# A change to a kernel

A Trainium2 kernel in Tile. Each change is traced through the code before it is run; then its result is given, and at the end why.

## The inputs

From the reference program:

~~~python
D_MODEL = 1024
BATCH = 1
SEQ = 256
DEPTH = 2
CHUNK = 64
Q_BLOCK = 128
N_MEM = 256
EPS = 1e-6
NEG_INF = -1e30
ROPE_THETA = 500000.0
RET_THETA = 10000.0
RET_HEADS = 4
RET_DK = 64
RET_DV = 128
MLA_HEADS = 8
MLA_Q_RANK = 256
MLA_KV_RANK = 128
MLA_NOPE = 64
MLA_ROPE = 32
MLA_DV = 64
DIFF_HEADS = 4
DIFF_HD = 64
DIFF_ROT = DIFF_HD // 4
N_BRANCH = 3
BRANCH_WIDTH = 512
CROSS_HEADS = 4
CROSS_HD = D_MODEL // CROSS_HEADS
D_FF = 2816
IN_SPLITS = (
    RET_HEADS * RET_DK,
    RET_HEADS * RET_DK,
    RET_HEADS * RET_DV,
    RET_HEADS * RET_DV,
    MLA_Q_RANK,
    MLA_KV_RANK + MLA_ROPE,
    2 * DIFF_HEADS * DIFF_HD,
    2 * DIFF_HEADS * DIFF_HD,
    2 * DIFF_HEADS * DIFF_HD,
    N_BRANCH * D_MODEL,
)
IN_WIDTH = sum(IN_SPLITS)
D_MIX = D_MODEL
SB_HEAD_DIM = 64
SB_HEADS = (D_MIX // 2) // SB_HEAD_DIM
SB_WIDTH = SB_HEADS * SB_HEAD_DIM
SB_BLOCK = 128
GLA_HEADS = 4
GLA_DV = (D_MIX // 2) // GLA_HEADS
GLA_DK = GLA_DV // 2
GLA_RANK = 16
N_GROUPS = 4
def setup_inputs(seed=0):
    out = dict(first_inputs(seed))
    for name, value in second_inputs(seed + 1).items():
        if name != "x":
            out[name + "_2"] = value
    return out
def setup_inputs(seed=0):
    import zlib
    import numpy as np
    out = dict(_drawn_inputs(seed))
    spreads = {}
    factors = {'mla_q_norm': 6.889,
     'mla_kv_norm': 3.339,
     'b_ada_2': 3.95,
     'norm_mix_2': 8.0,
     'norm_ffn_2': 8.0,
     'b_gk_2': 8.0,
     'q_gain_2': 8.0,
     'k_gain_2': 8.0,
     'gla_gain_2': 8.0,
     'b_router_grp_2': 8.0,
     'b_router_exp_2': 8.0}
    for name, (base, spread) in spreads.items():
        noise = np.random.default_rng([zlib.crc32(name.encode()), seed]).standard_normal(out[name].shape)
        drawn = base * np.exp(spread * noise) if base else spread * noise
        out[name] = __import__('jax').numpy.asarray(drawn.astype(out[name].dtype))
    for name, factor in factors.items():
        out[name] = (out[name] * factor).astype(out[name].dtype)
    return out
~~~

## The kernel

This version passes the check below. Parts that the changes do not touch are left out, as marked.

~~~python
import math
from collections import deque
from contextlib import ExitStack
import numpy as np
import concourse.bacc as bacc
import concourse.bass as bass
import concourse.tile as tile
from concourse import mybir
F32 = mybir.dt.float32
F32R = mybir.dt.float32r
BF16 = mybir.dt.bfloat16
I32 = mybir.dt.int32
AF = mybir.ActivationFunctionType
ALU = mybir.AluOpType
AX = mybir.AxisListType
PSUM = bass.MemoryType.PSUM
D = 1024
T = 256
DEPTH = 2
D_FF = 2816
NFB = D_FF // 256
EPS = 1e-6
NEG = -1e30
CHUNK = 64
MAGIC = 12582912.0
RET_H, MLA_H, DIFF_H, CROSS_H = 4, 8, 4, 4
ROPE_SETS = ((64, 10000.0), (32, 500000.0), (16, 500000.0))
HALVES = tuple(d // 2 for d, _ in ROPE_SETS)
NROPE = sum(HALVES)
HALF = (slice(0, 512), slice(512, 1024))
CAP = 32
SPLITS = 8
ORDERED = {mybir.EngineType.PE, mybir.EngineType.Activation, mybir.EngineType.DVE, mybir.EngineType.Pool}
SEGMENTS = {"win_mla": [(i * 416, 416) for i in range(4)],
            "wq_b": [(k * 768 + h * 384, 384) for h in range(2) for k in range(2)],
            "wkv_b": [(h * 512, 512) for h in range(2)],
            "wlr": [(0, 128)], "w_ada": []}
def rope_inverse():
    parts = []
    for dim, theta in ROPE_SETS:
        a = np.arange(0, dim, 2, dtype=np.float32) / np.float32(dim)
        p = np.power(float(theta), a.astype(np.float64)).astype(np.float32)
        parts.append((np.float32(1.0) / p).astype(np.float32))
    return np.concatenate(parts)
def constants():
    i = np.arange(128)
    c = {}
    c["ident"] = np.eye(128, dtype=np.float32)
    c["invf"] = np.broadcast_to(rope_inverse(), (128, NROPE)).copy()
    h = np.arange(RET_H, dtype=np.float32)
    lg = np.log(1.0 - 2.0 ** (-5.0 - h)).astype(np.float32).astype(np.float64)
    dec = np.zeros((128, RET_H, 384), np.float64)
    for (m0, n0, n1, c0) in ((0, 0, 256, 0), (128, 128, 256, 256)):
        m = (m0 + i)[:, None, None]
        n = np.arange(n0, n1)[None, None, :]
        seen = (m // CHUNK) <= (n // CHUNK)
        dec[:, :, c0:c0 + n1 - n0] = np.where(seen, np.exp(lg[None, :, None] * np.abs(n - m)), 0.0)
    c["decay"] = (dec * 64 ** -0.5).astype(np.float32).reshape(128, RET_H * 384)
    mrow = np.zeros((1, 512), np.float32)
    mrow[0, :64] = 1.0
    mrow[0, 128 + 64:128 + 128] = NEG
    mrow[0, 128 + 320:128 + 384] = NEG
    c["mrow"] = mrow
    same = (i[:, None] // CHUNK) == (i[None, :] // CHUNK)
# ... lines 65 to 83 left out
def lay_out(x, mem, positions, ffn1_norms, ffn1_w13, ffn1_w2, mix_norms, w_in, mla_q_norm,
# ... lines 85 to 116 left out
    d["w_ada"], d["b_ada"], d["n_mix2"], d["n_ffn2"] = w_ada_2, b_ada_2, norm_mix_2, norm_ffn_2
# ... lines 118 to 133 left out
class Stream:
    def __init__(self, kern, keys):
        self.kern, self.keys = kern, list(keys)
        self.raws, self.done, self.ready = [], set(), deque()
        self.items = [(i, c0, n) for i, key in enumerate(self.keys)
                      for c0, n in SEGMENTS.get(key[0], [(j * 512, 512) for j in range(4)])]
        self.emitted = self.released = 0
        self.load()
    def load(self):
        k = self.kern
        while len(self.raws) < len(self.keys) and len(self.raws) - len(self.done) < k.raws:
            name, index, _ = self.keys[len(self.raws)]
            self.raws.append(k.load(k.a[name][index]))
    def pump(self, n=SPLITS):
        while n and self.emitted < min(len(self.items), self.released + SPLITS):
            i, c0, w = self.items[self.emitted]
            if i >= len(self.raws):
                return
            last = self.emitted + 1 == len(self.items) or self.items[self.emitted + 1][0] != i
            self.ready.append((i, self.kern.split(self.raws[i], c0, w, self.keys[i][2] and self.emitted % 2)))
            self.emitted += 1
            if last:
                self.done.add(i)
                self.load()
            n -= 1
    def take(self, name, index):
        self.pump()
        i, w = self.ready.popleft()
        assert self.keys[i][:2] == (name, index), (self.keys[i], name, index)
        return w
    def release(self):
# ... lines 165 to 172 stand in the diff
        self.ctx = self.ctx0 = ExitStack()
    def pool(self, name, bufs=1, **kw):
        return self.ctx.enter_context(self.tc.tile_pool(name=name, bufs=bufs, **kw))
    def bank(self, name):
        return self.mmp.tile([128, 512], F32, tag="mm", name=name)
    def mm(self, name="mm"):
        return [self.bank("%s%d" % (name, t)) for t in range(2)]
    def tp(self, name="tp"):
        return self.tpp.tile([128, 512], F32, tag="tp", name=name)
    def load(self, ap):
        n = ap.shape[-1]
        raw = self.rawp.tile([128, 2048], F32, tag="raw", name="raw")
        self.nc.sync.dma_start(raw[:, :n], ap)
        return raw
    def split(self, raw, c0, n, pool=False):
        nc = self.nc
        hi = self.hlp.tile([128, 512], F32R, tag="hi", name="hi")[:, :n]
        lo = self.hlp.tile([128, 512], F32R, tag="lo", name="lo")[:, :n]
        nc.scalar.activation(hi, raw[:, c0:c0 + n], AF.Copy)
        eng = nc.gpsimd if pool else nc.vector
        eng.tensor_tensor(out=lo, in0=raw[:, c0:c0 + n], in1=hi.bitcast(F32), op=ALU.subtract)
        return hi, lo
    def hilo(self, hi, lo, src):
        self.nc.scalar.activation(hi, src, AF.Copy)
        self.nc.vector.tensor_sub(lo, src, hi.bitcast(F32))
    def mm3(self, out, x, w, start, stop):
        (xh, xl), (wh, wl) = x, w
        te = self.nc.tensor
        te.matmul(out, xh, wh, start=start, stop=False)
        te.matmul(out, xh, wl, start=False, stop=False)
        te.matmul(out, xl, wh, start=False, stop=stop)
    def spawn(self, gen, delay=0, queue=0):
        if not self.queues[queue]:
            self.ready[queue] = self.clock + delay
            self.queues[queue].append((gen, 0))
        else:
            self.queues[queue].append((gen, delay))
    def step(self, q):
        queue = self.queues[q]
        d = next(queue[0][0], None)
# ... lines 213 to 232 left out
                return
            for q in (1, 0):
                if self.queues[q]:
                    self.step(q)
        raise RuntimeError("tasks do not end")
    def dense(self, keys, kt, n, lhs, outs, mid=None):
        total = len(keys) * kt
        for i, key in enumerate(keys):
            for s in range(kt):
                k = i * kt + s
                w = self.st.take(*key)
                for t in range(2):
                    self.mm3(outs[t][:, :n], lhs(k, t), w, k == 0, k == total - 1)
                self.st.release()
                if mid and k in mid:
                    mid[k]()
                self.tick()
    def staggered(self, keys, lhs):
        outs = self.mm("first")
        parts = []
        te = self.nc.tensor
        def run(t):
            for k0 in (0, 4):
                if t == 0:
                    parts.extend(self.st.take(*keys[k0 // 4]) for _ in range(4))
                for k in range(k0, k0 + 4):
                    for i in range(2):
                        te.matmul(outs[t], lhs(k, t)[0], parts[k][i], start=(k == 0 and i == 0), stop=False)
                for k in range(k0, k0 + 4):
                    te.matmul(outs[t], lhs(k, t)[1], parts[k][0], start=False, stop=(k == 7))
                    if t == 1:
# ... lines 264 to 270 stand in the diff
        head = len(items) - tail
        for k, c in items[:head]:
            xs = [lhs(k, t) for t in range(2)]
            w = self.st.take(*keys[k // 2])
# ... lines 275 to 282 stand in the diff
        if closing:
            closing()
        parts = [(k, c, self.st.take(*keys[k // 2])) for k, c in items[head:]]
        for c in range(2):
            for k, cc, w in parts:
                if cc == c:
                    self.mm3(ys[0][c], xs[k, 0], w, k == 0, k == total - 1)
        def rest(n, pump=0):
            for k, c, w in parts[:n]:
                self.mm3(ys[1][c], xs[k, 1], w, k == 0, k == total - 1)
                self.st.release()
            del parts[:n]
            self.st.pump(pump)
        return ys, rest
    def rstd(self, out, ms, eps=EPS, mul=1.0):
        n = ms.shape[-1]
        tmp = self.small.tile([128, n], F32, tag="rs%d" % n, name="rs_tmp")
        if mul == 1.0:
            self.nc.vector.tensor_scalar_add(tmp, ms, eps)
        else:
            self.nc.vector.tensor_scalar(tmp, ms, mul, eps, op0=ALU.mult, op1=ALU.add)
        self.nc.gpsimd.tensor_tensor(out=out, in0=tmp, in1=self.mhalf[:, :n], op=ALU.pow)
    def gain(self, ap):
        g = self.gainp.tile([128, 1024], F32, tag="gain", name="gain")
        self.nc.sync.dma_start(g, ap.unsqueeze(0).to_broadcast([128, 1024]))
        return g
    def new_h(self):
        self.hfull = tuple(self.hp.tile([128, 2, 8, 128], F32R, tag=n, name=n) for n in ("hh", "hl"))
        return [tuple(z[:, t] for z in self.hfull) for t in range(2)]
    def to_fm_g(self, src, dst, nk):
        for k0 in range(0, nk, 4):
# ... lines 314 to 328 left out
    def rstd2(self, out, ms, eps=EPS):
        tmp = self.small.tile([128, 1], F32, tag="rs1", name="rs_tmp")
        self.nc.vector.tensor_scalar(tmp, ms[:, 0:1], ms[:, 1:2], eps, op0=ALU.add, op1=ALU.add)
        self.nc.gpsimd.tensor_tensor(out=out, in0=tmp, in1=self.mhalf[:, 0:1], op=ALU.pow)
    def A(self, name):
        return self.ap.tile([128, 2, 512], F32, tag="A", name=name)
    def A1(self, name):
        return self.A(name).rearrange("p a b -> p (a b)")
    def post_load(self, post):
        if post is None:
            return None
        if post[0] == "norm":
            return self.gain(post[1])
        return self.mod(*post[1:])
    def pre_load(self, pre):
        if pre is None:
            return None, lambda: None
        if pre[0] == "norm":
            return (self.gain(pre[1]), None), lambda: None
        g, sh, fix = self.mod_norm(*pre[1:])
        return (g, sh), fix
    def add_post(self, y, t, post, g, u, junk):
        nc, x = self.nc, self.x[t]
        if post[0] == "gate":
            for i, c in enumerate(HALF):
                nc.vector.tensor_mul(u[:, c], y[i], g[:, c])
            yield
            for i, c in enumerate(HALF):
                nc.vector.tensor_add(x[:, c], x[:, c], u[:, c])
            yield
            return
# ... lines 360 to 368 stand in the diff
        for c in HALF:
            nc.vector.scalar_tensor_tensor(x[:, c], u[:, c], rs, x[:, c], op0=ALU.mult, op1=ALU.add)
        yield
    def pre_norm(self, x, g, sh, junk, h):
        nc = self.nc
        ms = self.small.tile([128, 2], F32, tag="ms", name="ms")
        rs = self.small.tile([128, 1], F32, tag="r", name="rs")
        for i, c in enumerate(HALF):
            self.square_sum(ms[:, i:i + 1], x[:, c], D, junk[:, c])
            if sh is not None and i == 0:
                nc.vector.tensor_mul(h[:, c], x[:, c], g[:, c])
        self.rstd2(rs, ms)
        if sh is not None:
            nc.vector.tensor_mul(h[:, HALF[1]], x[:, HALF[1]], g[:, HALF[1]])
        for c in HALF:
            if sh is None:
                nc.vector.scalar_tensor_tensor(h[:, c], x[:, c], rs, g[:, c], op0=ALU.mult, op1=ALU.mult)
            else:
                nc.vector.scalar_tensor_tensor(h[:, c], h[:, c], rs, sh[:, c], op0=ALU.mult, op1=ALU.add)
    def boundary(self, ys, rest, post, gp, gn, first=None, filler=None, each=None):
        tiles = [(self.A1("u"), self.A1("h")) for t in range(2)]
        hT = self.new_h() if gn is not None and each is None else None
        posts = [self.add_post(ys[t], t, post, gp, *tiles[t]) if ys is not None else iter((0, 0)) for t in range(2)]
        def post_of(t):
            next(posts[t])
        def pre_of(t):
            if gn is not None:
                self.pre_norm(self.x[t], gn[0], gn[1], *tiles[t])
        def out_of(t):
            if gn is None:
                return None
            if each is not None:
                return each(t, tiles[t][1])
            self.to_fm(tiles[t][1], hT[t], 8)
            return hT[t]
        if filler is not None:
            post_of(0)
            post_of(1)
            filler([lambda: post_of(0), lambda: pre_of(0), lambda: post_of(1), lambda: pre_of(1),
                    lambda: out_of(0), lambda: out_of(1)])
            return hT
        rest = rest or (lambda n, pump=0: None)
        post_of(0)
        rest(1, 1)
        post_of(0)
        rest(1, 1)
        pre_of(0)
        rest(2, 2)
        rest(4)
        post_of(1)
        o0 = out_of(0)
        if first is None:
            post_of(1)
            pre_of(1)
            return [o0, out_of(1)]
        self.st.pump(2)
        post_of(1)
        outs, run = self.staggered(first, lambda k, t: (hT[t][0][:, k, :], hT[t][1][:, k, :]))
        run(0)
        pre_of(1)
# ... lines 429 to 438 stand in the diff
        if name in self.dbg:
            for t in range(2):
                self.nc.sync.dma_start(self.dbg[name][t * 128:(t + 1) * 128, :], self.x[t])
        if self.stop == name and not name.startswith("m"):
            self.close_splits()
        return self.stop == name
    def setup(self):
        nc, a = self.nc, self.a
        self.queues, self.ready, self.clock, self.flags = (deque(), deque()), [0, 0], 0.0, set()
        self.flip = 0
        self.cp = self.pool("const")
        self.xp = self.pool("xp")
        self.small = self.pool("small", bufs=4)
        self.ap = self.pool("ap", bufs=9)
        self.junkp = self.pool("junk", bufs=1)
        self.gainp = self.pool("gain", bufs=4)
        self.raws = 4
        self.rawp = self.pool("raw", bufs=self.raws)
        self.hp = self.pool("hp")
        self.mmp = self.pool("mmp", bufs=6, space=PSUM)
        self.tpp = self.pool("tpp", bufs=2, space=PSUM)
        cp = self.cp
        self.x = []
        for t in range(2):
            xt = self.xp.tile([128, D], F32, name="x%d" % t)
            nc.sync.dma_start(xt, a["x"][t * 128:(t + 1) * 128, :])
            self.x.append(xt)
        self.ident = cp.tile([128, 128], F32, name="ident")
        nc.sync.dma_start(self.ident, a["ident"])
        self.mhalf = cp.tile([128, 16], F32, name="mhalf")
        nc.gpsimd.memset(self.mhalf, -0.5)
    def open_splits(self, keys):
        self.hl_ctx = ExitStack()
        self.hlp = self.hl_ctx.enter_context(self.tc.tile_pool(name="hl", bufs=SPLITS, side="right"))
        self.st = Stream(self, keys)
    def close_splits(self):
        self.hl_ctx.close()
    def setup_rope(self):
# ... lines 477 to 481 left out
        with self.tc.tile_pool(name="ropew", bufs=1) as wp:
# ... lines 483 to 498 left out
            parts, rest = [], two_pi
            for bits in (5, 13, 21):
                p = math.floor(rest * 2 ** bits) / 2 ** bits
                parts.append(p)
                rest -= p
            parts.append(rest)
            for dst, q in ((self.sin, 0.0), (self.cos, 0.25)):
                n = wp.tile([128, 2, NROPE], F32, tag="n", name="n")
                r = wp.tile([128, 2, NROPE], F32, tag="r", name="r")
                nc.vector.tensor_scalar(n, ang, 1.0 / two_pi, q, op0=ALU.mult, op1=ALU.add)
                nc.vector.tensor_scalar_add(n, n, MAGIC)
                nc.vector.tensor_scalar_add(n, n, -MAGIC)
                nc.vector.scalar_tensor_tensor(r, n, -parts[0], ang, op0=ALU.mult, op1=ALU.add)
                for p in parts[1:]:
                    nc.vector.scalar_tensor_tensor(r, n, -p, r, op0=ALU.mult, op1=ALU.add)
                yield 1
                if q:
                    nc.vector.tensor_scalar_add(r, r, math.pi / 2)
                nc.vector.tensor_scalar_min(r, r, math.pi)
                nc.vector.tensor_scalar_max(r, r, -math.pi)
                nc.scalar.activation(dst, r, AF.Sin)
    def ffn_keys(self, l, which):
        quads = self.quads(l, which)
        ada = [(l2, slice(k * 128, (k + 1) * 128), slice(q * 2048, (q + 1) * 2048))
               for l2, q in quads for k in range(8)]
        keys = []
        for j in range(NFB):
            keys += [("w13_" + which, (l, 2 * j + i), j == 0) for i in range(2)]
            if j and ada:
                keys.append(("w_ada", ada.pop(0), False))
        for i in range(NFB):
            keys.append(("w2_" + which, (l, i), False))
            if ada and any(k // 2 == i for k in self.ADA_AT):
                keys.append(("w_ada", ada.pop(0), False))
        return keys
    ADA_AT = (0, 2, 5, 8, 11, 14)
    def quads(self, l, which):
        return [(q // 3, q % 3) for q in {"10": (0, 1), "20": (2, 3), "11": (4,), "21": (5,)}[which + str(l)]]
    def ffn(self, l, which, hT, ps, pre, first):
        nc, a, tc = self.nc, self.a, self.tc
        lhs = lambda k, t: (hT[t][0][:, k, :], hT[t][1][:, k, :])
# ... lines 540 to 546 stand in the diff
            def act_T(j, act, ah, al):
                tp = self.tp()
                for f in range(2):
                    for t in range(2):
                        nc.tensor.transpose(tp[:, f * 256 + t * 128:f * 256 + t * 128 + 128],
                                            act[:, t, f * 128:(f + 1) * 128], self.ident)
                self.hilo(ah, al, tp.rearrange("p (a b) -> p a b", a=2))
                self.flags.add((l, which, j))
                yield 0
# ... lines 556 to 562 stand in the diff
                    nc.scalar.activation(sil[:, t, :], ps[t][:, 0:256], AF.Silu)
                    nc.vector.tensor_mul(act[:, t, :], ps[t][:, 256:512], sil[:, t, :])
                ah = fp.tile([128, 2, 256], F32R, tag="ah%d" % j, name="ah%d" % j)
                al = fp.tile([128, 2, 256], F32R, tag="al%d" % j, name="al%d" % j)
                self.spawn(act_T(j, act, ah, al), 3, 1)
                acts.append((ah, al))
            def lhs2(k, t):
# ... lines 570 to 576 stand in the diff
        o = sum(HALVES[:si])
        c = self.cos[:, :, o:o + half].unsqueeze(2).to_broadcast([128, 2, heads, half])
        s = self.sin[:, :, o:o + half].unsqueeze(2).to_broadcast([128, 2, heads, half])
        x1, x2 = x[:, :, :, 0:half], x[:, :, :, half:rot]
        t1, t2 = (tmpp.tile([128, 512], F32, tag="rt", name="rt")[:, :2 * heads * half].rearrange(
            "p (t h d) -> p t h d", t=2, h=heads) for _ in range(2))
        nc.vector.tensor_mul(t1, x2, s)
        nc.vector.tensor_mul(t2, x1, s)
        nc.vector.tensor_mul(x1, x1, c)
        nc.vector.tensor_mul(x2, x2, c)
        nc.vector.tensor_sub(x1, x1, t1)
        nc.vector.tensor_add(x2, x2, t2)
    def evacuate(self, dst, ps):
        for t in range(2):
            self.nc.scalar.activation(dst[:, t, :], ps[t], AF.Copy)
    def copy(self, dst, src):
        self.flip ^= 1
        if self.flip:
            self.nc.scalar.activation(dst, src, AF.Copy)
        else:
            self.nc.vector.tensor_copy(dst, src)
    def transposes_g(self, dst, blocks, rows=128):
        n = len(blocks)
        for b0 in range(0, n, 4):
            w = min(4, n - b0)
            tp = self.tp()
            for j in range(w):
                self.nc.tensor.transpose(tp[:rows, j * 128:(j + 1) * 128], blocks[b0 + j], self.ident)
            self.copy(dst(b0, w), tp[:rows, :w * 128].rearrange("p (a b) -> p a b", a=w))
            yield 0.5
# ... lines 607 to 654 left out
        keys = [("win", (l, i), i < 2) for i in range(2)]
# ... lines 656 to 663 left out
    def mix(self, l, hT, ps, pre):
# ... lines 665 to 667 left out
        lhs = lambda k, t: (hT[t][0][:, k, :], hT[t][1][:, k, :])
        flag = lambda name: ("mix", l, name)
        done = lambda name: self.flags.add(flag(name))
        with ExitStack() as es:
# ... lines 672 to 676 left out
            def projection(b, name):
                ps = self.mm(name)
                self.dense([("win", (l, 2 * b)), ("win", (l, 2 * b + 1))], 4, 512, lhs, ps)
# ... lines 680 to 691 left out
            self.dense([("win_mla", (l, 0)), ("win_mla", (l, 1))], 4, 416, lhs, ps)
# ... lines 693 to 701 left out
            for t in range(2):
                for j, (c0, c1) in enumerate(((0, 256), (256, 384))):
                    nc.vector.scalar_tensor_tensor(qn[:, t, c0:c1], ps[t][:, c0:c1], rs[:, t, j:j + 1], gm[:, c0:c1],
                                                   op0=ALU.mult, op1=ALU.mult)
# ... lines 706 to 713 left out
            self.spawn(latent_T(), 3, 1)
# ... lines 715 to 726 left out
            for half in range(2):
                ps = self.mm("mq%d" % half)
                for k in range(2):
                    w = self.st.take("wq_b", (l, 0))
                    for t in range(2):
                        self.mm3(ps[t][:, :384], lat(k, t), w, k == 0, k == 1)
                    self.st.release()
# ... lines 734 to 743 left out
            self.spawn(heads_T(qT, qtm, "qT"), 3, 1)
# ... lines 745 to 750 left out
            for half in range(2):
                pk = self.mm("mkv%d" % half)
                w = self.st.take("wkv_b", (l, 0))
                for t in range(2):
                    self.mm3(pk[t], lat(2, t), w, True, True)
                self.st.release()
# ... lines 757 to 763 left out
            self.spawn(heads_T(kT, ktm, "kT"), 2, 0)
# ... lines 765 to 797 left out
            self.spawn(latent_pairs())
            branch = {0: (mh, ml)}
            def diff_heads():
# ... lines 801 to 811 left out
                for h in range(5):
                    if h < 4:
                        ps = self.mm("dsc")
                        for j in range(2):
                            r = slice(64 * j, 64 * j + 64)
# ... lines 817 to 819 left out
                    if h < 4:
# ... lines 821 to 823 left out
                        for q, (c0, c1) in enumerate(spans):
                            nc.vector.tensor_scalar_mul(P[:, 0, c0:c1], P[:, 0, c0:c1], rs[:, 0, q:q + 1])
                            nc.vector.scalar_tensor_tensor(P[:, 0, c0:c1], P[:, 1, c0:c1], rs[:, 1, q:q + 1],
                                                           P[:, 0, c0:c1], op0=ALU.mult, op1=ALU.add)
# ... lines 828 to 841 left out
            self.spawn(diff_heads())
# ... lines 843 to 854 left out
            def ret_pairs():
# ... lines 856 to 862 left out
                for hp in range(2):
                    ps = self.mm("rsc")
                    for j in range(2):
                        r = slice(64 * j, 64 * j + 64)
# ... lines 867 to 887 left out
            self.spawn(ret_pairs())
            zs = [None, None]
            def z_T(c):
                for t in range(2):
                    yield from self.to_fm_g(zs[c][:, t, :], tuple(z[:, 4 * c:4 * c + 4, :] for z in zT[t]), 4)
                done("z%d" % c)
            for n, name in enumerate(("latent", "diff", "ret")):
# ... lines 895 to 907 left out
                for c in range(2):
                    pp = self.mm("proj")
                    self.dense([("w_branch", (l, n, c))], 4, 512, bl, pp)
# ... lines 911 to 919 left out
                    if n == 2:
                        self.spawn(z_T(c), 2.5, 1)
# ... lines 922 to 926 left out
        return lambda filler: self.finish([("w_out", (l, i)) for i in range(4)], lz, ("norm", a["g_mix"][l, 1], False),
                                          pre, filler=filler)
    def cross_keys(self, l):
        keys = [("cross_wkv", (l, i), False) for i in range(6)]
# ... lines 931 to 934 left out
    def cross(self, l, fin, pre, first):
        nc, a, tc = self.nc, self.a, self.tc
        flag = lambda name: ("cross", l, name)
        done = lambda name: self.flags.add(flag(name))
        with ExitStack() as es:
# ... lines 940 to 943 left out
            mT = [tuple(wp.tile([128, 8, 128], F32R, tag="m%s%d" % (s, t), name="m%s%d" % (s, t)) for s in "hl")
# ... lines 945 to 954 left out
            self.spawn(memory())
# ... lines 956 to 959 left out
            def to_T(dst, name, b, lf, fl, mid=None):
                ps = self.mm("ckq")
                self.dense([(name, (l, 2 * b)), (name, (l, 2 * b + 1))], 4, 512, lf, ps, mid)
                tm = self.A("tm")
                self.evacuate(tm, ps)
                def run():
                    for t in range(2):
                        yield from self.transposes_g(lambda i, n: dst[:, 4 * b + i:4 * b + i + n, t * 128:(t + 1) * 128],
                                                     [tm[:, t, j * 128:(j + 1) * 128] for j in range(4)])
                    done(fl)
                self.spawn(run(), 4, 1)
            def values(b):
                ps = self.mm("cv")
                self.dense([("cross_wkv", (l, 4 + 2 * b)), ("cross_wkv", (l, 5 + 2 * b))], 4, 512, lm, ps)
                self.evacuate(V[:, :, b * 512:(b + 1) * 512], ps)
            def filler(steps):
# ... lines 976 to 978 left out
            hT = fin(filler)
            lhs = lambda k, t: (hT[t][0][:, k, :], hT[t][1][:, k, :])
            values(0)
            to_T(qT, "cross_wq", 0, lhs, "q0")
# ... lines 983 to 1034 left out
            self.spawn(when("q0", heads((0, 1))))
            values(1)
            ot += [tuple(wp.tile([128, 8, 128], F32R, tag="m%s%d" % (s, t), name="o%s%d" % (s, t)) for s in "hl")
                   for t in range(2)]
            to_T(qT, "cross_wq", 1, lhs, "q1")
            self.spawn(when("q1", heads((2, 3))))
            def lo(k, t):
                self.need(flag("h%d" % (k // 2)))
                return ot[t][0][:, k, :], ot[t][1][:, k, :]
            return self.finish([("cross_wo", (l, i)) for i in range(4)], lo, ("norm", a["g_cross"][l, 1], False), pre,
                               first=first)
    def ada_setup(self):
        nc = self.nc
        self.mod_dram = self.tc.dram_tile([DEPTH, 6 * D], F32, name="mods")
        c = self.cp.tile([128, 8], F32, name="cact")
        nc.sync.dma_start(c, self.a["cfm"])
        nc.scalar.activation(c, c, AF.Silu)
        self.cact = c
        self.ones = self.cp.tile([128, 128], F32, name="ones")
        nc.gpsimd.memset(self.ones, 1.0)
    def ada_step(self, l, q, k, fp):
        nc = self.nc
        def close():
            tp = self.tp("adap")
            acc = self.ada
            for g in range(4):
                nc.tensor.matmul(tp[32 * g:32 * g + 32, :], self.ones[:, 0:32], acc[:, g * 512:(g + 1) * 512],
                                 start=True, stop=True)
            row = fp.tile([128, 512], F32, tag="row", name="row")
            nc.vector.tensor_copy(row, tp)
            for g in range(4):
# ... lines 1066 to 1081 stand in the diff
        b = self.A1("bmod")
        nc.sync.dma_start(m, self.mod_dram[l, i * D:(i + 1) * D].unsqueeze(0).to_broadcast([128, D]))
        nc.sync.dma_start(b, self.a["b_ada"][l, i * D:(i + 1) * D].unsqueeze(0).to_broadcast([128, D]))
        nc.gpsimd.tensor_tensor(out=m, in0=m, in1=b, op=ALU.add)
        return m
    def mod_norm(self, l, i, norm):
        sh = self.mod(l, i)
        g = self.mod(l, i + 1)
        n = self.A1("nmod")
        self.nc.sync.dma_start(n, norm.unsqueeze(0).to_broadcast([128, D]))
        return g, sh, lambda: self.nc.vector.scalar_tensor_tensor(g, g, 1.0, n, op0=ALU.add, op1=ALU.mult)
    def setup_block2(self):
        nc, a, cp = self.nc, self.a, self.cb
        self.tri = cp.tile([128, 6, 128], F32, name="tri")
        nc.sync.dma_start(self.tri, a["tri"].rearrange("p (a b) -> p a b", a=6))
        self.misc = cp.tile([128, 64], F32, name="misc")
        nc.sync.dma_start(self.misc, a["misc"])
        self.down = self.misc[:, 38:46]
        self.wr = cp.tile([128, DEPTH, 288], F32, name="wr")
        self.br = cp.tile([128, DEPTH, 36], F32, name="br")
        for l in range(DEPTH):
            nc.sync.dma_start(self.wr[:, l, :], a["w_router"][l])
            nc.sync.dma_start(self.br[:, l, :], a["b_router"][l].unsqueeze(0).to_broadcast([128, 36]))
        self.identb = cp.tile([128, 128], BF16, name="identb")
        self.maskb = cp.tile([128, 384], BF16, name="maskb")
        self.beforeb = cp.tile([128, 128], BF16, name="beforeb")
        self.onesb = cp.tile([128, 128], BF16, name="onesb")
        self.negones = cp.tile([128, 128], F32, name="negones")
        self.causal = cp.tile([128, 128], I32, name="causal")
        nc.gpsimd.memset(self.maskb, 0.0)
# ... lines 1112 to 1114 left out
        def rest():
# ... lines 1116 to 1120 left out
        self.spawn(rest(), 4)
# ... lines 1122 to 1127 left out
        keys = [("win2", (l, i), i < 2) for i in range(4)] + [("wlr", (l,), False)]
        keys += [("win2", (l, i), False) for i in (6, 7, 4, 5, 8, 9, 10, 11)]
        return keys + [("w_out2", (l, i), False) for i in range(4)]
    def mix2(self, l, hT, ps, pre, each):
        nc, a, tc = self.nc, self.a, self.tc
        te, A, hfull = nc.tensor, self.A, self.hfull
        lhs = lambda k, t: (hT[t][0][:, k, :], hT[t][1][:, k, :])
        flag = lambda name: ("mix2", l, name)
        done = lambda name: self.flags.add(flag(name))
# ... lines 1137 to 1143 left out
        def projection(b, name):
            ps = self.mm(name)
            self.dense([("win2", (l, 2 * b)), ("win2", (l, 2 * b + 1))], 4, 512, lhs, ps)
# ... lines 1147 to 1158 left out
        def normed(i, ps):
# ... lines 1160 to 1175 left out
            def run():
                for t in range(2):
                    yield from self.transposes_g(lambda b, w: qk[:, 4 * i + b:4 * i + b + w, t * 128:(t + 1) * 128],
                                                 [tm[:, t, j * 128:(j + 1) * 128] for j in range(4)])
                done("qk%d" % i)
            self.spawn(run(), 5, 1)
        normed(0, ps)
        normed(1, projection(1, "sbk"))
        wlh, wll = self.st.take("wlr", (l,))
        tpl = self.tp("lrt")
        for k in range(8):
            w, (xh, xl) = slice(k * 16, k * 16 + 16), (z[:, :, k, :] for z in hfull)
# ... lines 1188 to 1190 left out
        self.st.release()
# ... lines 1192 to 1197 left out
        def gates():
# ... lines 1199 to 1221 left out
            nc.vector.scalar_tensor_tensor(ex[0], g[:, :, 0:256], 0.125, ex[0], op0=ALU.mult, op1=ALU.mult)
# ... lines 1223 to 1229 left out
        self.spawn(gates(), 1, 1)
        ps = projection(3, "sbv")
        sbv = A("sbv")
        self.evacuate(sbv, ps)
        def stick(pairs):
            ps = w = None
            for hp in list(pairs) + [None]:
# ... lines 1237 to 1249 left out
                for j in range(2):
                    r = slice(64 * j, 64 * j + 64)
# ... lines 1252 to 1260 left out
                for j in range(2):
                    nc.vector.scalar_tensor_tensor(s1[:, j, :], ps[j][:, 0:384], 0.0, s1[:, j, :],
                                                   op0=ALU.max, op1=ALU.add)
                yield 4
                for j in range(2):
                    kw = dict(start=False, stop=True, skip_group_check=True)
                    te.matmul(ps[j][:, 0:384], self.tri[:, 2, :], s1[:, j, :], **kw)
                    te.matmul(ps[j][:, 128:256], self.negones, s1[:, j, 256:384], **kw)
# ... lines 1269 to 1279 left out
        def linear():
# ... lines 1281 to 1284 left out
            place = lambda t, h: slice((2 * t + h // 2) * 128, (2 * t + h // 2 + 1) * 128)
            for t in range(2):
                for h in range(4):
                    r = slice(64 * (h % 2), 64 * (h % 2) + 64)
                    cs = slice(t * 128, (t + 1) * 128)
# ... lines 1290 to 1296 left out
            for c in range(3):
                t, r = c // 2, slice(64 * (c % 2), 64 * (c % 2) + 64)
# ... lines 1299 to 1302 left out
                for hp in range(2):
                    for j in range(2):
                        rr = slice(64 * j, 64 * j + 64)
# ... lines 1306 to 1308 left out
                        else:
                            nc.vector.scalar_tensor_tensor(S[rr, hp, c, :], S[rr, hp, c - 1, :],
                                                           dec[rr, hp * 4 + c:hp * 4 + c + 1], src,
                                                           op0=ALU.mult, op1=ALU.add)
                yield 1
            ps = self.mm("go")
            for t in range(2):
                for h in range(4):
                    cs = slice(h * 128, (h + 1) * 128)
                    j, pl = h % 2, place(t, h)
                    te.matmul(ps[j][:, pl], sc[:, j, pl], gv[:, t, cs], start=True, stop=True)
                    for c in (2 * t, 2 * t + 1):
                        if c:
                            r = slice(64 * (h % 2), 64 * (h % 2) + 64)
# ... lines 1323 to 1338 left out
        self.spawn(attention())
        ps = projection(2, "gqk")
# ... lines 1341 to 1343 left out
        ps = projection(4, "gv")
# ... lines 1345 to 1347 left out
        ps = projection(5, "gr")
# ... lines 1349 to 1361 left out
        self.spawn(gated_T(), 3, 1)
# ... lines 1363 to 1367 left out
        def closing():
            es.close()
            self.rawa = self.moe_ctx.enter_context(tc.tile_pool(name="rawa", bufs=4))
        hs = self.finish([("w_out2", (l, i)) for i in range(4)], lo, ("gate", l, 2), pre, each=each, closing=closing)
# ... lines 1372 to 1382 left out
    def moe(self, l, hs, pre):
        nc, a, tc = self.nc, self.a, self.tc
        te, ve = nc.tensor, nc.vector
        with self.moe_ctx as es:
# ... lines 1387 to 1389 left out
            post = ("gate", l, 5)
# ... lines 1391 to 1416 left out
            ve.scalar_tensor_tensor(sl, o1, -3e38, sl, op0=ALU.mult, op1=ALU.add)
# ... lines 1418 to 1444 left out
            ve.tensor_scalar(rank, sel, -4096.0, 4096.0, op0=ALU.mult, op1=ALU.add)
# ... lines 1446 to 1448 left out
            def one_round():
                pools = [self.rawa] * 4 + [self.rawp] * self.raws + [rawb] * 4
                turn = [0]
                def load(ap):
                    p = pools[turn[0] % len(pools)]
                    turn[0] += 1
                    raw = p.tile([128, 2048], F32, tag="raw", name="raw")
                    nc.sync.dma_start(raw, ap)
                    return raw
# ... lines 1458 to 1477 left out
                gate = self.post_load(post)
                ys = [self.mm("ymoe%d" % t) for t in range(2)]
                for q in range(8):
                    gu = self.tp("gu")
                    for k in range(8):
                        raw = load(a["w_gu"][l, q, k])
                        for e in range(4):
                            te.matmul(gu[32 * e:32 * e + 32, :], xg[:, k, 32 * e:32 * e + 32],
                                      raw[:, e * 512:(e + 1) * 512], start=(k == 0), stop=(k == 7))
# ... lines 1487 to 1502 left out
                    ve.scalar_tensor_tensor(sil, sil, cs[:, q:q + 1], gu[:, 256:512], op0=ALU.mult, op1=ALU.mult)
# ... lines 1504 to 1514 left out
                    for f in range(2):
                        for half in range(2):
                            raw = load(a["w_dn"][l, q, 2 * f + half])
                            for e in range(4):
                                te.matmul(dn[half][32 * e:32 * e + 32, :], aT[:, f, 32 * e:32 * e + 32],
                                          raw[:, e * 512:(e + 1) * 512], start=(f == 0), stop=(f == 1))
# ... lines 1521 to 1524 left out
                    for t in range(2):
                        for half in range(2):
                            for i, y in enumerate((yh, yl)):
                                te.matmul(ys[t][half], PT[:, t, :], y[:, half, :],
                                          start=(q == 0 and i == 0), stop=(q == 7 and i == 1))
                for t in range(2):
                    for _ in self.add_post(ys[t], t, post, gate, self.A1("u"), None):
# ... lines 1532 to 1538 left out
        if pre is None:
            return None
        self.open_splits(self.mix2_keys(1))
        gn, fix = self.pre_load(pre)
        with tc.manual_schedule(engines=ORDERED):
            fix()
            return self.boundary(None, None, None, None, gn, first=[("win2", (1, 0)), ("win2", (1, 1))])
    def body(self):
# ... lines 1547 to 1549 left out
        keys = []
# ... lines 1551 to 1554 left out
        with self.tc.manual_schedule(engines=ORDERED):
            with ExitStack() as self.ctx:
# ... lines 1557 to 1559 left out
                h, ps = self.boundary(None, None, None, None, gain, first=pair("w13_1", 0))
                self.spawn(self.setup_rope(), 50)
                for l in range(DEPTH):
# ... lines 1563 to 1569 left out
                    pre, first = (gn("g_ffn1", 1, 0), pair("w13_1", 1)) if l == 0 else (("mod", 0, 0, a["n_mix2"][0]), pair("win2", 0))
                    h, ps = self.ffn(l, "2", h, ps, pre, first)
# ... lines 1572 to 1587 left out
    def run(self):
        with self.ctx0:
            self.body()
            for t in range(2):
                self.nc.sync.dma_start(self.out[t * 128:(t + 1) * 128, :], self.x[t])
def build(nc, arrays, dbg=(), stop=None):
# ... lines 1594 to 1596 left out
    with tile.TileContext(nc) as tc:
        Kernel(nc, tc, aps, out, dbg, stop).run()
# ... lines 1599 to 1606 left out
~~~

## The check

Each version is built for the chip and then run in the instruction-level simulator with its race detector on. The run must end, and the outputs must be finite and agree with the reference within bounds. A version can fail by a data race, a semaphore race, a deadlock, NaN or inf, wrong values, a read of memory that it has not written, or a refusal by the build. The simulator fills memory that was never written with NaN and refuses most reads of bytes that still belong to an earlier tile. Tile gives a tile its slot at its first write; tiles of one tag take their slots in the order in which the code first writes them, while other ready work may be reordered; a deadlock over slots is found when the kernel is built.

## Change 1, to the kernel above

~~~diff
--- before.py
+++ after.py
@@ -165,8 +165,10 @@
         self.released += 1
     def raw(self, name, index):
         i = next(i for i, key in enumerate(self.keys) if key[:2] == (name, index))
+        return i, self.raws[i]
+    def taken(self, i):
         self.done.add(i)
-        return self.raws[i]
+        self.load()
 class Kernel:
     def __init__(self, nc, tc, a, out, dbg=None, stop=None):
         self.nc, self.tc, self.a, self.out, self.dbg, self.stop = nc, tc, a, out, dbg or {}, stop
@@ -264,7 +266,7 @@
                         self.st.release()
                         self.st.pump(1)
         return outs, run
-    def dense_out(self, keys, lhs, tail, closing=None, mid=None):
+    def dense_out(self, keys, lhs, tail, closing=None, mid=(), ada=None):
         ys = [self.mm("y%d" % t) for t in range(2)]
         total = 2 * len(keys)
         items = [(k, c) for k in range(total) for c in range(2)]
@@ -275,8 +277,8 @@
             for t in range(2):
                 self.mm3(ys[t][c], xs[t], w, k == 0, k == total - 1)
             self.st.release()
-            if mid and c == 1 and k in mid:
-                mid[k]()
+            if k + c / 2 in mid:
+                ada()
             self.tick()
         xs = {(k, t): lhs(k, t) for k, _ in items[head:] for t in range(2)}
         self.drain()
@@ -360,9 +362,10 @@
         ms = self.small.tile([128, 2], F32, tag="ms", name="ms")
         rs = self.small.tile([128, 1], F32, tag="r", name="rs")
         f = 2.0 if post[2] else 1.0
-        nc.vector.tensor_mul(u[:, HALF[0]], y[0], g[:, HALF[0]])
         for i, c in enumerate(HALF):
             self.square_sum(ms[:, i:i + 1], y[i], D / f ** 2, junk[:, c])
+            if i == 0:
+                nc.vector.tensor_mul(u[:, c], y[i], g[:, c])
         self.rstd2(rs, ms, EPS * f ** 2)
         nc.vector.tensor_mul(u[:, HALF[1]], y[1], g[:, HALF[1]])
         yield
@@ -429,10 +432,10 @@
         out_of(1)
         run(1)
         return hT, outs
-    def finish(self, keys, lhs, post, pre, closing=None, mid=None, **kw):
+    def finish(self, keys, lhs, post, pre, closing=None, mid=(), ada=None, **kw):
         gp = self.post_load(post)
         gn, fix = self.pre_load(pre)
-        ys, rest = self.dense_out(keys, lhs, 0 if "filler" in kw else SPLITS, closing, mid)
+        ys, rest = self.dense_out(keys, lhs, 0 if "filler" in kw else SPLITS, closing, mid, ada)
         fix()
         return self.boundary(ys, rest, post, gp, gn, **kw)
     def dump(self, name):
@@ -540,7 +543,7 @@
         n13, n2 = "w13_" + which, "w2_" + which
         with tc.tile_pool(name="ffn", bufs=1) as fp:
             acts = []
-            adas = [self.ada_step(l2, q, k, fp) for l2, q in self.quads(l, which) for k in range(8)]
+            adas = [f for l2, q in self.quads(l, which) for k in range(8) for f in self.ada_step(l2, q, k, fp)]
             def ada():
                 if adas:
                     adas.pop(0)()
@@ -556,7 +559,7 @@
             for j in range(NFB):
                 if j:
                     ps = self.mm("gu")
-                    self.dense([(n13, (l, 2 * j)), (n13, (l, 2 * j + 1))], 4, 512, lhs, ps, {3: ada})
+                    self.dense([(n13, (l, 2 * j)), (n13, (l, 2 * j + 1))], 4, 512, lhs, ps, {2: ada, 3: ada, 4: ada, 5: ada})
                 both = self.A("act")
                 sil, act = both[:, :, 0:256], both[:, :, 256:512]
                 for t in range(2):
@@ -570,7 +573,7 @@
                 self.need((l, which, k // 2))
                 return tuple(z[:, k % 2, t * 128:(t + 1) * 128] for z in acts[k // 2])
             return self.finish([(n2, (l, i)) for i in range(NFB)], lhs2, ("norm", a["g_ffn" + which][l, 1], True), pre,
-                               first=first, mid={k: ada for k in self.ADA_AT})
+                               first=first, mid=[k + i for k in self.ADA_AT for i in (0, 0.5, 1, 1.5)], ada=ada)
     def rope(self, x, heads, si, rot, tmpp):
         nc = self.nc
         half = rot // 2
@@ -1066,16 +1069,21 @@
                 c0 = q * 2048 + g * 512
                 nc.sync.dma_start(self.mod_dram[l:l + 1, c0:c0 + 512], row[32 * g:32 * g + 1, :])
             yield 0
-        def run():
-            raw = self.st.raw("w_ada", (l, slice(k * 128, (k + 1) * 128), slice(q * 2048, (q + 1) * 2048)))
+        def run(j):
+            i, raw = self.st.raw("w_ada", (l, slice(k * 128, (k + 1) * 128), slice(q * 2048, (q + 1) * 2048)))
+            c = slice(j * 512, (j + 1) * 512)
+            if k == 0 and j == 0:
+                self.ada = fp.tile([128, 2048], F32, tag="ada", name="ada")
             if k == 0:
-                self.ada = fp.tile([128, 2048], F32, tag="ada", name="ada")
-                nc.vector.tensor_scalar_mul(self.ada, raw, self.cact[:, 0:1])
+                nc.vector.tensor_scalar_mul(self.ada[:, c], raw[:, c], self.cact[:, 0:1])
             else:
-                nc.vector.scalar_tensor_tensor(self.ada, raw, self.cact[:, k:k + 1], self.ada, op0=ALU.mult, op1=ALU.add)
-            if k == 7:
-                self.spawn(close(), 5, 1)
-        return run
+                nc.vector.scalar_tensor_tensor(self.ada[:, c], raw[:, c], self.cact[:, k:k + 1], self.ada[:, c],
+                                               op0=ALU.mult, op1=ALU.add)
+            if j == 3:
+                self.st.taken(i)
+                if k == 7:
+                    self.spawn(close(), 5, 1)
+        return [lambda j=j: run(j) for j in range(4)]
     def mod(self, l, i):
         nc = self.nc
         m = self.gainp.tile([128, 1024], F32, tag="gain", name="mod")
~~~

### Trace

**Step 1. Hunks in order.**
- `Stream.raw` returns `(i, raw)`. The new `taken(i)` does `done.add(i)` and `load()`, which touches tag `raw` (4 slots).
- `dense_out` has new parameters `mid=()` and `ada=None`, and tests `k + c / 2 in mid`.
- `add_post`: the multiply of half 0 into `u` moves behind the first `square_sum`. This touches `u`, `junk` (both tag "A") and PSUM `y[0]`.
- `finish` forwards `mid, ada`.
- `ffn`: `adas` becomes a flat list of quarter functions. `dense` calls one at k = 2, 3, 4, 5, and `finish` gets 24 half-step positions.
- `ada_step`: `run(j)` works on columns j*512 to (j+1)*512 of `self.ada` and `raw`. It calls `taken` at j == 3 and spawns `close` at k == 7, j == 3.

**Step 2. Is the raw tile loaded when quarter 0 asks for it?** `self.raws[i]` would raise if it were not.
- For j ≥ 1, keys put w13 at 3j-1 and 3j, and the ada key at 3j+1.
- `pump` keeps `emitted` at `released + 8`. At dense j, k = 2, the take has 8j+10 items emitted.
- w13 blocks 0 to 2j+1 are therefore done (2j+2 keys), plus adas 1 to j-1. That is 3j+1 done.
- `len(self.raws) - len(self.done) < 4` gives 3j+5 loaded, so the last index is 3j+4.
- For j = 1 the done keys are 0 to 3 and the loaded keys 0 to 7, with ada key 4 among them. The entry is right too: `staggered` takes 8 items and pumps 8 more.
- The lookup holds.

**Step 3. Does holding the ada raw longer starve the split stream?** An empty `ready` would break `popleft`.
- In dense j at k = 2 the undone keys are 3j+1 to 3j+4.
- At the take of k = 4, 3j+2 is fully split and 3j+5 loads. At k = 5 the fourth quarter calls `taken`, and 3j+6 loads.
- The next dense needs 3j+3 first (present) and then 3j+5 (present).
- At j = 10, w2_0 is 32, ada11 is 33 and w2_1 is 34. After k = 5 the undone keys are 33, 34, 35 (ada12) and 36 (w2_2).

**Step 4. The `dense_out` trips.** Item n = 2k + c.
- n = 0: w2_1 is finished and 37 (ada13) loads, leaving 33, 35, 36, 37 undone. ada11 runs at n = 0 to 3 (k + c/2 = 0, 0.5, 1, 1.5), then 38 (w2_3) loads.
- n = 4: w2_2 is finished and 39 loads. ada12 runs at n = 4 to 7, then 40 loads.
- n = 8: w2_3 is done and 41 loads.
- n = 10 to 13: ada13. At n = 12, w2_4 is done and 42 loads. At n = 13 the split needs w2_5 (41), which is present.
- n = 16 to 19: ada14, with w2_5 done and 44 loaded. n = 22 to 25: ada15. n = 28 to 31: ada16.
- The head has 44 - 8 = 36 items, so position 15.5 (n = 31) is inside it.
- 10 dense calls of 4 and 6 groups of 4 make 64 quarters, which is 16 adas. With one quad, 32 are used by j = 8, and `if adas` makes the remaining calls do nothing.
- No take goes unfed.

**Step 5. Can the new `load()` in `taken` close a slot cycle?** `taken` is called after the quarter's vector instruction is written, so every reader of the old tile precedes the new DMA in the code. At most four tiles are undone, against `bufs=self.raws` = 4. The new tile waits only on earlier instructions. No cycle forms.

**Step 6. Is every byte of `self.ada` written before it is read?** For k == 0, four `tensor_scalar_mul` quarters write 512 columns each, 2048 in all. For k ≥ 1 each quarter reads and writes its own columns, which the previous k wrote. `lambda j=j` binds the quarter, and `k` and `q` are parameters of `ada_step`. The operands are SBUF tiles starting at partition 0 with a [128,1] scalar, so the Trainium skill's rule on start quadrants for two SBUF inputs of a VectorE instruction is met.

**Step 7. Can `close` see the next quad's tile?** It reads `acc = self.ada` only when its task first runs.
- For two quads, ada 8 (k == 7) ends at dense 8, k = 5. Ada 9 (k == 0) rebinds `self.ada` at dense 9, k = 2.
- The old gap was dense 8 k = 3 to dense 9 k = 3, or 8 ticks. The new gap holds the ticks of k = 5, 6, 7, 0, 1, which is 5. `self.spawn(close(), 5, 1)` has delay 5, so the margin is zero.
- Queue 1 before that: `act_T` of block 7 was spawned with delay 3 at clock C. It runs around k = 2 or 3 and yields 0, so the queue should be empty by k = 5. Then `self.ready[queue] = self.clock + delay` is C+5+5 = C+10.
- If `tick` advances the clock by 1 before it compares, the tick of dense 9 k = 1 stands at C+10. `close` then runs one position before the rebinding.
- If it compares first, `close` runs in the tick after the quarter at k = 2. It would then read `acc` with three quarters unwritten.
- The body of `tick` is left out, so this is not settled by a printed line. `act_T` of block 8 is appended behind `close` and cannot delay it.

**Step 8. Correction on the single slot of tag "ada".** Beyond the binding, the slot must be free. If `close` runs first, its matmuls are already written on PE ahead of the vector write that needs the slot, so that write simply waits. The second quad's `close` is spawned at n = 31, and it has run by the end of `self.drain()`, before the tail and before `fp` closes.

**Step 9. `add_post` order.** `junk` is now first written before `u`, both of tag "A" with 9 slots. The order of first writes swaps, but any slot needed is freed by code already written. `u[:, HALF[0]]` is still written before the `scalar_tensor_tensor` that reads it. The Trainium skill warns that ScalarE and VectorE may not touch one PSUM bank at once. The moved multiply and `square_sum` both only read `y[0]`, and Tile orders same-bank accesses of two engines. `pre_norm` uses only x, so the gate path and its `junk=None` are unaffected.

**Step 10. Callers.** The other `finish` calls pass `filler`, `first`, `each` or `closing`. With `mid=()` the test is false and `ada` is never called. `dense` keeps its dictionary form, and `to_T` passes its own `mid`. The only printed user of `Stream.raw` unpacks the pair.

**Step 11. Weighing.** The stream counts, slots and coverage close. The riskiest access is `acc = self.ada` in `close`, whose printed delay of 5 exactly equals the five ticks before rebinding. It closes by `self.ready[queue] = self.clock + delay` if the clock advances before the comparison, the more natural form. Failing that, an unwritten read would come first. The forecast is a pass, with that doubt.

Verdict before the run: it passes the check (chance of passing: 71 in 100).

### Result

The version passed the check.

## Why change 1 passed

A near version produced NaN or inf:

~~~text
NonfiniteError: mods_95 has 131072 nan elements, 100%
~~~

From that version to this one:

~~~diff
--- before.py
+++ after.py
@@ -29,5 +29,4 @@
 NROPE = sum(HALVES)
 HALF = (slice(0, 512), slice(512, 1024))
-HALF4 = tuple(slice(i * 512, (i + 1) * 512) for i in range(4))
 CAP = 32
 SPLITS = 8
@@ -545,9 +544,8 @@
         with tc.tile_pool(name="ffn", bufs=1) as fp:
             acts = []
-            adas = [self.ada_step(l2, q, k, fp) for l2, q in self.quads(l, which) for k in range(8)]
+            adas = [f for l2, q in self.quads(l, which) for k in range(8) for f in self.ada_step(l2, q, k, fp)]
             def ada():
-                if adas and next(adas[0], 1):
-                    adas.pop(0)
-                    ada()
+                if adas:
+                    adas.pop(0)()
             def act_T(j, act, ah, al):
                 tp = self.tp()
@@ -1072,19 +1070,19 @@
                 nc.sync.dma_start(self.mod_dram[l:l + 1, c0:c0 + 512], row[32 * g:32 * g + 1, :])
             yield 0
-        def run():
+        def run(j):
             i, raw = self.st.raw("w_ada", (l, slice(k * 128, (k + 1) * 128), slice(q * 2048, (q + 1) * 2048)))
+            c = slice(j * 512, (j + 1) * 512)
+            if k == 0 and j == 0:
+                self.ada = fp.tile([128, 2048], F32, tag="ada", name="ada")
             if k == 0:
-                self.ada = fp.tile([128, 2048], F32, tag="ada", name="ada")
-            for c in HALF4:
-                if k == 0:
-                    nc.vector.tensor_scalar_mul(self.ada[:, c], raw[:, c], self.cact[:, 0:1])
-                else:
-                    nc.vector.scalar_tensor_tensor(self.ada[:, c], raw[:, c], self.cact[:, k:k + 1], self.ada[:, c],
-                                                   op0=ALU.mult, op1=ALU.add)
-                yield
-            self.st.taken(i)
-            if k == 7:
-                self.spawn(close(), 5, 1)
-        return run()
+                nc.vector.tensor_scalar_mul(self.ada[:, c], raw[:, c], self.cact[:, 0:1])
+            else:
+                nc.vector.scalar_tensor_tensor(self.ada[:, c], raw[:, c], self.cact[:, k:k + 1], self.ada[:, c],
+                                               op0=ALU.mult, op1=ALU.add)
+            if j == 3:
+                self.st.taken(i)
+                if k == 7:
+                    self.spawn(close(), 5, 1)
+        return [lambda j=j: run(j) for j in range(4)]
     def mod(self, l, i):
         nc = self.nc
~~~

The easiest place to break is the last quarter of a quad, where `taken` and `close` must still happen. `ffn` makes 10 dense calls of 4 positions plus 6 × 4 = 24 in `finish`. That is 64 calls for 16 × 4 = 64 quarters, with none to spare. `if j == 3:` puts `taken` and `spawn(close(), 5, 1)` inside the fourth quarter's own call.

The near version put them behind the fourth `yield`, so a fifth call had to resume the generator. That call came free as the next one's first quarter, except after the sixteenth: a 65th call does not exist. In a two-quad `ffn` the second `close` is therefore never spawned and its 2048 columns of `mod_dram` stay unwritten. A [128, D] broadcast read of one such row is 128 × 1024 = 131072 elements, all NaN, as the message says. It names the tensor, not the read; likely one from the second quad.

By the same code (not run alone), call 33 spawned the first quad's `close` and at once rebound `self.ada`, so `acc` would be the wrong tile. Now the rebinding comes five ticks after the spawn. The rule comes from the code.

On a chip. No chip run of this version is shown, and a pass in the simulator leaves that open.

The trace in hindsight. The forecast was right. Steps 4 and 8 decided it: 64 quarters in 64 calls, and the last one spawning `close` at n = 31, inside the 36-item head and before `self.drain()`. The counts in steps 2 to 4 recount correctly.

Step 9 is false in "`pre_norm` uses only x": it also writes `junk` and `h` and reads `g` and `sh`. What shields the gate path with `junk=None` is the early `return` in `add_post`.

Step 7 rested on the left-out body of `tick`. The pass settles that `close` takes `acc` from the right tile in the simulator. Step 9's "any slot needed is freed by code already written" was not counted; the pass shows no deadlock there.

To carry over. When work is split into callbacks run at fixed positions, count positions against pieces and check that the closing action runs inside the last piece's own call. Check also that a task started later reads a shared name before it is rebound.
